# A change to a kernel

A Trainium2 kernel in Tile. Each change is traced through the code before it is run; then its result is given, and at the end why.

## The inputs

From the reference program:

~~~python
D_MODEL = 2048
BATCH = 1
SEQ = 256
DEPTH = 2
D_GROUP = D_MODEL // 2
HEAD_DIM = 128
N_MLSTM = D_GROUP // HEAD_DIM
RWKV_HEAD = 64
N_RWKV = D_GROUP // RWKV_HEAD
N_RET = D_GROUP // HEAD_DIM
N_GDN = D_GROUP // HEAD_DIM
RWKV_DECAY_RANK = max(32, int(round(1.8 * D_GROUP ** 0.5 / 32)) * 32)
RWKV_AAA_RANK = RWKV_DECAY_RANK
RWKV_GATE_RANK = max(32, int(round(0.6 * D_GROUP ** 0.8 / 32)) * 32)
CONV_WIDTH = 4
CHUNK = 64
D_FF = ((8 * D_MODEL + 767) // 768) * 256
ALPHA = (2 * DEPTH) ** 0.25
BETA = (8 * DEPTH) ** -0.25
LN_EPS = 1e-5
RWKV_LN_EPS = 64e-5
ROPE_BASE = 10000.0
RET_GAMMA_BASE = 5.0
A_SIZES = (D_GROUP, D_GROUP, D_GROUP, D_GROUP, N_MLSTM, N_MLSTM)
B_SIZES = (D_GROUP, D_GROUP, D_GROUP, RWKV_DECAY_RANK, RWKV_AAA_RANK, RWKV_GATE_RANK)
C_SIZES = (D_GROUP, D_GROUP, D_GROUP, D_GROUP)
D_SIZES = (D_GROUP, D_GROUP, D_GROUP, D_GROUP, N_GDN, N_GDN)
A_COLS = sum(A_SIZES)
B_COLS = sum(B_SIZES)
C_COLS = sum(C_SIZES)
D_COLS = sum(D_SIZES)
~~~

The reference program's inputs, by name, type and shape:

~~~text
x: float32 [1, 256, 2048]
c: float32 [1, 2048]
positions: int32 [1, 256]
ada_w: float32 [2, 2, 2048, 6144]
ada_b: float32 [2, 2, 6144]
ln_g: float32 [2, 2, 2048]
ln_b: float32 [2, 2, 2048]
ab_w_in: float32 [1, 2048, 7472]
ab_w_out: float32 [1, 2048, 2048]
mlstm_conv_w: float32 [1, 4, 2048]
mlstm_gate_b: float32 [1, 16]
mlstm_norm_g: float32 [1, 1024]
rwkv_mu: float32 [1, 3360]
rwkv_w0: float32 [1, 1024]
rwkv_w2: float32 [1, 64, 1024]
rwkv_a0: float32 [1, 1024]
rwkv_a2: float32 [1, 64, 1024]
rwkv_g2: float32 [1, 160, 1024]
rwkv_k_k: float32 [1, 1024]
rwkv_k_a: float32 [1, 1024]
rwkv_r_k: float32 [1, 1024]
rwkv_ln_g: float32 [1, 1024]
rwkv_ln_b: float32 [1, 1024]
cd_w_in: float32 [1, 2048, 8208]
cd_w_out: float32 [1, 2048, 2048]
ret_norm_g: float32 [1, 1024]
gdn_conv_w: float32 [1, 4, 3072]
gdn_a_log: float32 [1, 8]
gdn_dt_bias: float32 [1, 8]
gdn_norm_g: float32 [1, 1024]
ffn_w_gate: float32 [2, 2048, 5632]
ffn_w_up: float32 [2, 2048, 5632]
ffn_w_down: float32 [2, 5632, 2048]
~~~

## The kernel

This version passes the check below. Parts that the changes do not touch are left out, as marked.

~~~python
import math
from contextlib import ExitStack
import numpy as np
import concourse.bass as bass
from concourse import mybir
F32 = mybir.dt.float32
F32R = mybir.dt.float32r
I32 = mybir.dt.int32
AF = mybir.ActivationFunctionType
ALU = mybir.AluOpType
AX = mybir.AxisListType
PSUM = bass.MemoryType.PSUM
DRAM = bass.MemoryType.DRAM
P = 128
T = 256
NT = T // P
D = 2048
KT = D // P
KG = D // 512
# ... lines 20 to 26 left out
LEVELS = (2, 4, 8, 16, 32, 64)
COLS = {}
# ... lines 29 to 34 left out
NCOLS = _n
# ... lines 36 to 42 left out
def constants():
# ... lines 44 to 50 left out
    after = ((u > 63) & (u <= t)).astype(np.float64) - ((u <= 63) & (u > t))
    before = ((u > 63) & (u < t)).astype(np.float64) - ((u <= 63) & (u >= t))
# ... lines 53 to 58 left out
    lev = []
# ... lines 60 to 76 left out
    for cols in columns:
# ... lines 78 to 82 left out
def lay_out(x, c, positions, ada_w, ada_b, ln_g, ln_b, ab_w_in, ab_w_out, mlstm_conv_w, mlstm_gate_b, mlstm_norm_g,
# ... lines 84 to 91 left out
    cols = np.zeros((P, NCOLS), np.float32)
# ... lines 93 to 119 left out
    tiles = sum([span(4 * g, 4) + span(KT + 4 * g, 4) for g in range(KG)], []) + span(2 * KT, KT)
# ... lines 121 to 127 left out
    tiles = sum([span(b0 + 1024 * j + 128 * c, 128) for c in range(8) for j in range(3)], [])
# ... lines 129 to 143 left out
    for l in range(2):
# ... lines 145 to 147 left out
        for n in THIRDS:
            dn.append(blocks(ffn_w_down[l][512 * k0:512 * (k0 + n)], [span(512 * j, 512) for j in range(4)]))
# ... lines 150 to 156 left out
class Trunk:
    def __init__(self, tc, ins, out, stack):
        self.tc, self.nc, self.ins, self.out = tc, tc.nc, ins, out
        def pool(name, bufs, **kw):
            return stack.enter_context(tc.tile_pool(name=name, bufs=bufs, **kw))
        self.fix = pool("fix", 1)
        self.raw_p = pool("raw", 3)
        self.split_p = pool("split", 3)
        self.h_p = pool("hp", 4)
        self.a_p = pool("ap", 5)
# ... lines 167 to 192 stand in the diff
        return self.mix.tile(shape, F32, tag=tag, bufs=bufs, name=self.name("v"))
    def col(self, name, i=0, rows=P, base=0):
        o, w = COLS[name]
        return self.cols[base:base + rows, o + i:o + i + 1]
    def con(self, name, rows=P):
        o, w = CONS[name]
        return self.cons[:rows, o:o + w]
    def setup(self):
        nc, fix = self.nc, self.fix
        self.cols = fix.tile([P, NCOLS], F32, name="cols_sb")
        nc.sync.dma_start(self.cols[:], self.ins["cols"])
        self.cons = fix.tile([P, NCONS], F32, name="cons_sb")
        nc.sync.dma_start(self.cons[:], self.ins["cons"])
        self.ident = self.con("ident")
        self.sc = fix.tile([P, D], F32, name="silu_c")
        nc.sync.dma_start(self.sc[:], self.ins["crow"].to_broadcast([P, D]))
        nc.scalar.activation(self.sc[:], self.sc[:], AF.Silu)
        o = COLS["mu_r"][0]
        self.keep = fix.tile([P, 27], F32, name="one_less_mu")
        nc.vector.tensor_scalar(self.keep[:], self.cols[:, o:o + 27], -1.0, 1.0, ALU.mult, ALU.add)
        self.nkk = fix.tile([P, 16], F32, name="minus_kk")
        nc.vector.tensor_scalar(self.nkk[:, 0:8], self.cols[:, COLS["k_k"][0]:COLS["k_k"][0] + 8], -1.0, None, ALU.mult)
        nc.vector.tensor_scalar(self.nkk[:, 8:16], self.cols[:, COLS["k_a"][0]:COLS["k_a"][0] + 8], -1.0, 1.0, ALU.mult, ALU.add)
        self.rows = fix.tile([P, 32], F32, name="rows_sb")
        nc.sync.dma_start(self.rows[:], self.ins["rows"].to_broadcast([P, 32]))
# ... lines 218 to 223 stand in the diff
            if self.ada_next < 192:
                self.ada_unit(self.ada_next, deep)
                self.ada_next += 1
    def ada_unit(self, u, deep):
# ... lines 228 to 230 left out
        if deep and i % 2:
            w = self.a8([P, D])
# ... lines 233 to 237 left out
        ob = COLS["adab"][0] + 48 * sub
        if i < 32:
# ... lines 240 to 242 left out
            s = slice(4 * g, 4 * g + 4)
            sh, sc, bi = self.sh[:, s], self.ab[:, s], self.ab[:, 16 + 4 * g:20 + 4 * g]
            v.tensor_tensor(sh, m[:, i - 7:i - 3], self.cols[:, ob + i - 7:ob + i - 3], ALU.add)
            v.scalar_tensor_tensor(sc, m[:, i - 3:i + 1], 1.0, self.cols[:, ob + i - 3:ob + i + 1], ALU.add, ALU.add)
            if sub == 0:
                v.tensor_copy(bi, sh)
            else:
                og, ol = COLS["lng"][0] + 16 * (sub - 1) + 4 * g, COLS["lnb"][0] + 16 * (sub - 1) + 4 * g
                v.tensor_tensor(bi, self.cols[:, ol:ol + 4], sc, ALU.mult)
# ... lines 252 to 267 stand in the diff
        return w
    def split(self, src, n, ahead=2000):
        nc = self.nc
        with self.tc.high_priority(offset=ahead):
            w = self.raw(src)
            parts = []
            for i in range(2):
                hi = self.split_p.tile([P, 1024], F32R, tag="hi", name=self.name("hi"))
                lo = self.split_p.tile([P, 1024], F32R, tag="lo", name=self.name("lo"))
                ws = w[:, 2 * n * i:2 * n * (i + 1)]
                nc.scalar.activation(hi[:, :2 * n], ws, AF.Copy)
                nc.vector.tensor_tensor(lo[:, :2 * n], ws, hi[:, :2 * n], ALU.subtract)
                parts.append((hi, lo))
        return parts
    def unit(self, src, n, act, banks, start, stop, ahead=2000):
        parts = self.split(src, n, ahead)
        mm = self.nc.tensor.matmul
        for i in range(2):
            hi, lo = parts[i]
            for t in range(NT):
                ts = slice(P * t, P * t + P)
                for j in range(2):
                    k = 2 * i + j
                    ah, al = act[:, 0, k, ts], act[:, 1, k, ts]
                    wh, wl = hi[:, n * j:n * j + n], lo[:, n * j:n * j + n]
                    o = banks[t][:, :n]
                    first = start and k == 0
                    mm(o, ah, wh, start=first, stop=False)
# ... lines 296 to 302 stand in the diff
            self.fill(ada)
        return banks
    def fill(self, rate):
        self.ada_credit = getattr(self, "ada_credit", 0.0) + rate
        while self.ada_credit >= 0.999 and self.ada_next < self.ada_limit:
            self.ada(1)
            self.ada_credit -= 1.0
    def scaled_into(self, act, k, src, scale):
        self.nc.scalar.activation(act[:, 0, k, :], src, AF.Copy, scale=scale)
# ... lines 312 to 316 left out
    def first_h(self, g):
        nc = self.nc
        act = self.h_p.tile([P, 2, 4, T], F32R, tag="h", name=self.name("h"))
        for k2 in range(2):
            h32 = self.t2([P, 2, T])
            x = self.t2([P, 2, T])
# ... lines 323 to 334 left out
        for _ in range(3):
# ... lines 336 to 420 left out
    def ffn(self, l, x, h):
# ... lines 422 to 424 left out
        rate = 48.0 / 88 if l == 0 else 16.0 / 64
        y = [self.y8([P, D]) for _ in range(NT)]
        stats = [self.tiny([P, 24], "st", 2) for _ in range(NT)]
        j0 = d0 = 0
        for third, m in enumerate(THIRDS):
            a = []
            for j in range(j0, j0 + m):
                u0 = (l * NFB + j) * 8
                banks = self.product([gu[u0 + i] for i in range(4)], 512, h, rate)
                gs = self.q4([P, NT, 512])
                for t in range(NT):
                    nc.scalar.activation(gs[:, t, :], banks[t][:], AF.Silu)
                banks = self.product([gu[u0 + 4 + i] for i in range(4)], 512, h, rate)
                act = self.a8([P, 2, 4, T], F32R)
                for t in range(NT):
                    nc.vector.tensor_tensor(gs[:, t, :], banks[t][:], gs[:, t, :], ALU.mult)
                    b = self.bank()
                    for k in range(4):
                        nc.tensor.transpose(b[:, P * k:P * k + P], gs[:, t, P * k:P * k + P], self.ident)
                    ts = slice(P * t, P * t + P)
                    bv = b[:].rearrange("p (k t) -> p k t", k=4)
# ... lines 446 to 451 stand in the diff
                if third == 0:
                    self.first_sum(y, banks, n)
                elif third == 1:
                    self.next_sum(y, banks, n)
                    self.residual(y, x, n)
                else:
                    self.last_sum(y, banks, n, stats)
# ... lines 459 to 493 stand in the diff
                                     fill=0.0, base=0, channel_multiplier=-1)
    def unit_diagonal(self, x, n):
        self.nc.gpsimd.affine_select(x, x, pattern=[[0, n], [1, P]], compare_op=ALU.not_equal, fill=1.0, base=0, channel_multiplier=-1)
    def shifted(self, out, src, mu, rows=P):
        o = COLS[mu[0]][0] + mu[1] - COLS["mu_r"][0]
        self.nc.scalar.activation(out, src, AF.Copy, scale=self.keep[:rows, o:o + 1])
        self.nc.vector.scalar_tensor_tensor(out[:, 1:T], src[:, 0:T - 1], self.col(*mu, rows=rows), out[:, 1:T], ALU.mult, ALU.add)
    def rwkv_low(self, banks):
        nc = self.nc
        z = self.q4([P, NT, 288])
        self.g16 = self.fix.tile([P, NT, 16], F32, name="gates")
        for t in range(NT):
            nc.scalar.activation(z[:, t, :], banks[t][:, 0:288], AF.Copy)
            nc.vector.tensor_tensor(self.g16[:, t, :], banks[t][:, 288:304], self.rows[:, 0:16], ALU.add)
        lr = self.q4([P, 3, T])
        self.lr = lr
        b = [self.bank(), self.bank()]
        for t in range(NT):
            nc.tensor.transpose(b[0][:64, P * t:P * t + P], z[:, t, 0:64], self.ident)
            nc.tensor.transpose(b[0][:96, T + P * t:T + P * t + P], z[:, t, 64:160], self.ident)
            nc.tensor.transpose(b[1][:, P * t:P * t + P], z[:, t, 160:288], self.ident)
        self.shifted(lr[:64, 0, :], b[0][:64, 0:T], ("mu_w", 0), 64)
        self.shifted(lr[:96, 1, :], b[0][:96, T:2 * T], ("mu_a", 0), 96)
        self.shifted(lr[:, 2, :], b[1][:, 0:T], ("mu_g", 0))
        nc.vector.memset(lr[64:65, 0, :], 1.0)
        nc.scalar.activation(lr[:64, 0, :], lr[:64, 0, :], AF.Tanh)
# ... lines 520 to 541 stand in the diff
        nc = self.nc
        w = self.q4([P, 3, T])
        s = slice(T * i, T * i + T)
# ... lines 545 to 558 stand in the diff
        ct = c % 2
# ... lines 560 to 580 stand in the diff
        rho = B["rho"][:, :, 2 * ct:2 * ct + 2]
        v.tensor_scalar(rho, b[:, T:T + 4].rearrange("p (t h) -> p t h", t=NT), 1e-24, None, ALU.max)
# ... lines 583 to 599 stand in the diff
            nc.tensor.transpose(b[:, T + P * x:T + P * x + P], bk[:, ct, x, 0, :], self.ident)
        nc.scalar.activation(B["vb"][:, 0, :, P * ct:P * ct + P], tok(b[:, 0:T]), AF.Copy)
        nc.scalar.activation(B["bkt"][:, ct], b[:, T:2 * T].rearrange("p (x s) -> p x s", x=2), AF.Copy)
    def rwkv_heads(self, B):
        nc, v = self.nc, self.nc.vector
        mm = nc.tensor.matmul
        ar, bk, rho = B["ar"], B["bk"], B["rho"]
        mk = self.a8([P, 2, 8, P])
        rbkr = self.a8([P, 8, 2, P])
        heads = [(c, h) for c in range(2) for h in range(2)]
        for t in range(NT):
            for c, h in heads:
                r = slice(64 * h, 64 * h + 64)
                j = 4 * t + 2 * c + h
                b = self.bank()
                for x in range(2):
                    mm(b[:, T * x:T * x + T], bk[r, c, x, t, :], ar[r, c, t].rearrange("p x s -> p (x s)"), start=True, stop=True)
                nc.scalar.activation(mk[:, 0, j, :], b[:, 0:P], AF.Copy, scale=rho[:, t, 2 * c + h:2 * c + h + 1])
                nc.scalar.activation(mk[:, 1, j, :], b[:, 2 * P:3 * P], AF.Copy)
                v.tensor_copy(rbkr[:, j], b[:].rearrange("p (k x s) -> p k x s", k=2, x=2)[:, :, 1, :])
            js = slice(4 * t, 4 * t + 4)
# ... lines 621 to 627 stand in the diff
        for t in range(NT):
            xb = self.bank()
            for c, h in heads:
                d = 2 * c + h
                if t and h == 0:
                    mm(xb[:, P * c:P * c + P], ar[:, c, t, 0, :], s0[:, c, :], start=True, stop=False)
                mm(xb[:, 64 * d:64 * d + 64], mk[:, 1, 4 * t + d, :], V[:, t, 64 * d:64 * d + 64], start=t == 0, stop=t == 0 or h == 1)
            x = self.t1([P, T])
            nc.scalar.activation(x[:], xb[:, 0:T], AF.Copy)
            for d in range(4):
                mm(xb[:, T + 64 * d:T + 64 * d + 64], dt[:, 4 * t + d, :], x[:, 64 * d:64 * d + 64], start=True, stop=True)
            sa = self.t1([P, 4, 64])
            v.tensor_tensor(sa[:], xb[:, T:2 * T].rearrange("p (h i) -> p h i", h=4), rho[:, t, :].unsqueeze(2).to_broadcast([P, 4, 64]), ALU.mult)
            for c, h in heads:
                d = 2 * c + h
                o = yb[:, T * t + 64 * d:T * t + 64 * d + 64]
                if t and h == 0:
                    mm(yb[:, T * t + P * c:T * t + P * c + P], ar[:, c, t, 1, :], s0[:, c, :], start=True, stop=False)
                mm(o, rbkr[:, 4 * t + d, 1, :], V[:, t, 64 * d:64 * d + 64], start=t == 0, stop=False)
                mm(o, rbkr[:, 4 * t + d, 0, :], sa[:, d, :], start=False, stop=t == 0 or h == 1)
            if t == 0:
                sb = self.bank()
                for c, h in heads:
                    r, d = slice(64 * h, 64 * h + 64), 2 * c + h
# ... lines 652 to 658 stand in the diff
                    nc.scalar.activation(s0[r, c, 64 * h:64 * h + 64], sb[r, 64 * d:64 * d + 64], AF.Copy, scale=B["scol"][r, c:c + 1])
        mv, rs = self.tiny([P, 8, 2], "mv", 2), self.tiny([P, 8])
        for j in range(8):
            st = self.tiny([P, 6])
            v.bn_stats(st[:], yb[:, 64 * j:64 * j + 64])
            v.bn_aggr(mv[:, j, :], st[:])
        va = self.tiny([P, 8])
        v.tensor_scalar(va[:], mv[:, :, 1], 64e-5, None, ALU.add)
        self.rsqrt(rs[:], va[:], [P, 8])
        v.scalar_tensor_tensor(va[:], mv[:, :, 0], -1.0, rs[:], ALU.mult, ALU.mult)
        yn = self.t2([P, NT, T])
# ... lines 670 to 673 left out
        for c in range(2):
            for t in range(NT):
                nc.tensor.transpose(b[:, T * c + P * t:T * c + P * t + P], yn[:, t, P * c:P * c + P], self.ident)
        gb = self.bank()
        for c in range(2):
            cc = 2 * B["i"] + c
            o = self.t1([P, T])
            nc.scalar.activation(o[:], b[:, T * c:T * c + T], AF.Identity, bias=self.col("rlnb", cc), scale=self.col("rlng", cc))
            v.tensor_tensor(o[:], o[:], B["vb"][:, 1, c, :], ALU.add)
            g = gb[:, T * c:T * c + T]
            mm(g, B["w"][:, 2, P * c:P * c + P], self.lr[:, 2, :], start=True, stop=False)
            mm(g, B["w"][64:96, 1, P * c:P * c + P], self.lr[64:96, 1, :], start=False, stop=True)
            v.tensor_tensor(o[:], g, o[:], ALU.mult)
            self.into(self.yT[2 + cc // 4], slice(0, T), o[:], cc % 4)
# ... lines 688 to 694 stand in the diff
            h.append(self.first_h(g))
            for p in range(4):
                self.unit(srcs[p][g], 304 if p == 0 else 512, h[g], banks[p], g == 0, g == KG - 1, 0)
        return h, banks[:1] + [self.by_tokens(b) for b in banks[1:]]
    def rwkv(self, h, rate, early):
# ... lines 700 to 735 stand in the diff
                out = outs[i + j]
                nc.scalar.activation(out, o[:] if len(out.shape) == 2 else o[:].rearrange("p (t s) -> p t s", t=NT), AF.Silu)
    def heads_out(self, src, act, gname, tile0):
        nc = self.nc
        for i in range(0, 4, 2):
            b = self.bank()
            for j in range(2):
                for t in range(NT):
                    nc.tensor.transpose(b[:, T * j + P * t:T * j + P * t + P], src[:, t, P * (i + j):P * (i + j) + P], self.ident)
            for j in range(2):
                self.scaled_into(act, i + j, b[:, T * j:T * j + T], self.col(gname, tile0 + i + j))
    def mlstm_gates(self):
        nc, v, fix = self.nc, self.nc.vector, self.fix
        f = self.g16[:, :, 8:16]
        self.lf = fix.tile([P, NT, 8], F32, name="log_f")
        sp = self.tiny([P, NT, 8])
# ... lines 752 to 755 left out
        for t in range(NT):
            nc.tensor.transpose(b[:8, P * t:P * t + P], self.g16[:, t, 0:8], self.ident)
            nc.tensor.transpose(b[:8, T + P * t:T + P * t + P], self.lf[:, t, :], self.ident)
# ... lines 759 to 769 left out
    def mlstm_weights(self, h):
        nc = self.nc
        mm = nc.tensor.matmul
# ... lines 773 to 775 left out
        L = self.t1([P, NT, P])
        for t in range(NT):
            nc.gpsimd.tensor_scalar(L[:, t, :], sl, self.lf[:, t, h:h + 1], None, ALU.mult)
        b = self.bank()
        e = self.ident[:8, h:h + 1].to_broadcast([8, P])
        mm(b[:, 0:T], L[:, 0, :], tro, start=True, stop=False)
        mm(b[:, P:T], self.lf[:, 1, h:h + 1].to_broadcast([P, P]), tr, start=False, stop=False)
        mm(b[:, 0:T], e, self.mneg[:], start=False, stop=True)
        mm(b[:, T:T + P], L[:, 1, :], tr, start=True, stop=False)
        mm(b[:, T:T + P], e, self.mneg[:, P:T], start=False, stop=True)
        E = self.t2([P, 3, P])
# ... lines 787 to 795 left out
    def mlstm_group(self, g, w, h, rate):
        nc, v = self.nc, self.nc.vector
        mm = nc.tensor.matmul
# ... lines 799 to 805 stand in the diff
        for t, b in enumerate(product(2)):
            nc.scalar.activation(so[:, t, :], b[:], AF.Sigmoid)
        va = self.q4([P, NT, 4, P + 1])
        nc.gpsimd.memset(va[:, :, :, P:P + 1], 1.0)
        for t, b in enumerate(product(3)):
            nc.scalar.activation(va[:, t, :, 0:P], b[:].rearrange("p (h d) -> p h d", h=4), AF.Copy)
        nm = self.q4([P, NT, 4, P + 1])
        st = self.tiny([P, NT, 4, 2], "mv", 2)
        for j in range(4):
            E = self.mlstm_weights(4 * g + j)
            b = self.scores(qt[:, j, :], kt[:, j, :])
# ... lines 817 to 819 left out
            mm(b[:, 0:n], E[:, 0, :], va[:, 0, j, :], start=True, stop=True)
            mm(b[:, n:2 * n], E[:, 1, :], va[:, 0, j, :], start=True, stop=False)
            mm(b[:, n:2 * n], E[:, 2, :], va[:, 1, j, :], start=False, stop=True)
            nc.scalar.activation(nm[:, :, j, :], b[:, 0:2 * n].rearrange("p (t d) -> p t d", t=NT), AF.Copy)
            for t in range(NT):
                s6 = self.tiny([P, 6])
                v.bn_stats(s6[:], nm[:, t, j, 0:P])
                v.bn_aggr(st[:, t, j, :], s6[:])
        hs = slice(4 * g, 4 * g + 4)
# ... lines 829 to 842 left out
        self.yT[g] = self.a8([P, 2, 4, T], F32R)
        self.heads_out(so, self.yT[g], "mng", 4 * g)
    def gdn_gates(self, banks):
        nc, v, fix = self.nc, self.nc.vector, self.fix
        shape = [P, NT, 8]
# ... lines 848 to 866 left out
    def gdn_group(self, g, product, rest):
        nc, v = self.nc, self.nc.vector
        mm = nc.tensor.matmul
        hs = slice(4 * g, 4 * g + 4)
# ... lines 871 to 873 left out
        vt = self.q4([P, 4, T])
        self.conv(product(), [vt[:, j, :] for j in range(4)], "gconv", 16 + 4 * g)
        b = self.bank()
        for j in range(4):
            sq = self.t2([P, NT, 2, P])
            nc.scalar.activation(sq[:], kq[:, j], AF.Square)
            for t in range(NT):
                for x in range(2):
                    o = 8 * x + 4 * t + j
                    mm(b[:, o:o + 1], sq[:, t, x, :], self.con("ones")[:, 0:1], start=True, stop=True)
        shape = [P, NT, 4]
        ss = self.tiny([P, 2, NT, 4])
        rn = self.tiny([P, 2, NT, 4], "rn", 2)
        v.tensor_scalar(ss[:], b[:, 0:16].rearrange("p (x t h) -> p x t h", x=2, t=NT), 1e-6, None, ALU.add)
        self.rsqrt(rn[:].rearrange("p x t h -> p (x t h)"), ss[:].rearrange("p x t h -> p (x t h)"), [P, 16])
        nk, wt, wn = (self.tiny(shape, n, 2) for n in ("nk", "wt", "wn"))
        v.tensor_tensor(nk[:], ss[:, 0], rn[:, 0], ALU.mult)
        v.tensor_tensor(wt[:], rn[:, 0], rn[:, 0], ALU.mult)
        v.tensor_tensor(wt[:], wt[:], self.beta[:, :, hs], ALU.mult)
        v.tensor_scalar(wn[:], wt[:], -1.0, None, ALU.mult)
        xv = self.q4([P, NT, 4, P])
        for t in range(NT):
            b = self.bank()
# ... lines 897 to 903 stand in the diff
        nc.scalar.activation(ktok[:], b[:].rearrange("p (h d) -> p h d", h=4), AF.Copy)
        ma = self.a8([P, 2, 8, P])
        sl, tr = self.con("sl"), self.con("tr")
# ... lines 907 to 913 stand in the diff
            nc.scalar.activation(gam[:], gb[:].rearrange("p (h s) -> p h s", h=4), AF.Exp)
            for i in range(0, 4, 2):
                b = self.bank()
                for j in range(2):
                    mm(b[:, T * j:T * j + T], kq[:, i + j, t, 0, :], kq[:, i + j, t].rearrange("p x s -> p (x s)"), start=True, stop=True)
                bv = b[:].rearrange("p (j x s) -> p j x s", j=2, x=2)
                for j in range(2):
                    v.scalar_tensor_tensor(ma[:, 0, 4 * t + i + j, :], bv[:, j, 0, :], wn[:, t, i + j:i + j + 1], gam[:, i + j, :], ALU.mult, ALU.mult)
                v.tensor_tensor(ma[:, 1, 4 * t + i:4 * t + i + 2, :], bv[:, :, 1, :], gam[:, i:i + 2, :], ALU.mult)
            js = slice(4 * t, 4 * t + 4)
# ... lines 924 to 930 stand in the diff
        o = self.q4([P, NT, 4, P])
        S = None
        for t in range(NT):
            if t:
                b = self.bank()
                for j in range(4):
                    mm(b[:, P * j:P * j + P], kq[:, j, t, 0, :], S[:, j, :], start=True, stop=True)
                for j in range(4):
                    ng = self.tiny([P, 1])
                    v.tensor_scalar(ng[:], self.egc[:, 1, 4 * g + j:4 * g + j + 1], -1.0, None, ALU.mult)
                    v.scalar_tensor_tensor(xv[:, t, j, :], b[:, P * j:P * j + P], ng[:], xv[:, t, j, :], ALU.mult, ALU.add)
                b = self.bank()
                for j in range(4):
                    mm(b[:, P * j:P * j + P], kq[:, j, t, 1, :], S[:, j, :], start=True, stop=True)
                v.tensor_tensor(o[:, t], four(b), bc(self.egc[:, 1, hs]), ALU.mult)
            b = self.bank()
            for j in range(4):
                mm(b[:, P * j:P * j + P], dt[:, 4 * t + j, :], xv[:, t, j, :], start=True, stop=True)
            wv = self.t2([P, 4, P])
            v.tensor_tensor(wv[:], four(b), bc(wt[:, t, :]), ALU.mult)
            b = self.bank()
            for j in range(4):
                mm(b[:, P * j:P * j + P], ma[:, 1, 4 * t + j, :], wv[:, j, :], start=True, stop=True)
            if t:
                v.tensor_tensor(o[:, t], four(b), o[:, t], ALU.add)
            else:
                nc.scalar.activation(o[:, t], four(b), AF.Copy)
                v.tensor_tensor(wv[:], wv[:], bc(self.egc[:, 2, hs]), ALU.mult)
# ... lines 959 to 968 stand in the diff
        v.tensor_tensor(x[:], rn[:, 1], rn[:, 1], ALU.mult)
        v.tensor_tensor(x[:], x[:], ms[:], ALU.mult)
        v.tensor_scalar(x[:], x[:], 1.0 / (DH * DH), 1e-6, ALU.mult, ALU.add)
        self.rsqrt(s[:], x[:], shape)
# ... lines 973 to 978 left out
        self.yT[2 + g] = self.a8([P, 2, 4, T], F32R)
        self.heads_out(sz, self.yT[2 + g], "gdng", 4 * g)
    def rotations(self):
        nc, v = self.nc, self.nc.vector
        pi = self.fix.tile([P, NT], I32, name="positions")
        nc.sync.dma_start(pi[:], self.ins["pos"])
        pf = self.fix.tile([P, NT], F32, name="positions_f")
        v.tensor_copy(pf[:], pi[:])
        self.cos = self.fix.tile([P, NT, 64], F32, name="cos")
        self.sin = self.fix.tile([P, NT, 64], F32, name="sin")
        a, k = self.t1([P, NT, 64]), self.t1([P, NT, 64])
        for t in range(NT):
            v.tensor_scalar(a[:, t, :], self.con("freq"), pf[:, t:t + 1], None, ALU.mult)
        magic = 1.5 * 2.0 ** 23
        v.tensor_scalar(k[:], a[:], 1.0 / (2.0 * math.pi), magic, ALU.mult, ALU.add)
# ... lines 994 to 997 left out
        for c in (c1, c2, c3):
            v.scalar_tensor_tensor(a[:], k[:], -c, a[:], ALU.mult, ALU.add)
        v.tensor_scalar(a[:], a[:], math.pi, -math.pi, ALU.min, ALU.max)
        nc.scalar.activation(self.sin[:], a[:], AF.Sin)
        v.scalar_tensor_tensor(a[:], a[:], -1.0, a[:], ALU.mult, ALU.max)
        v.tensor_scalar(a[:], a[:], -1.0, math.pi / 2, ALU.mult, ALU.add)
# ... lines 1004 to 1029 stand in the diff
        nc, v = self.nc, self.nc.vector
        mm = nc.tensor.matmul
        qt = self.rotated(product())
        kt = self.rotated(product())
        sg = self.q4([P, NT, 512])
        for t, b in enumerate(product()):
            nc.scalar.activation(sg[:, t, :], b[:], AF.Silu)
        vv = self.q4([P, NT, 512])
        for t, b in enumerate(product()):
            nc.scalar.activation(vv[:, t, :], b[:], AF.Copy)
        o = self.q4([P, NT, 4, P])
        mv = self.tiny([P, NT, 4, 2], "mv", 2)
        for j in range(4):
            tab = self.t2([P, 384])
            nc.sync.dma_start(tab[:], self.ins["ret"][4 * g + j])
            b = self.scores(qt[:, j, :], kt[:, j, :])
            v.tensor_tensor(tab[:], b[:, 0:384], tab[:], ALU.mult)
            b = self.bank()
            d = slice(P * j, P * j + P)
            mm(b[:, 0:P], tab[:, 0:P], vv[:, 0, d], start=True, stop=True)
            mm(b[:, P:T], tab[:, P:T], vv[:, 0, d], start=True, stop=False)
            mm(b[:, P:T], tab[:, T:T + P], vv[:, 1, d], start=False, stop=True)
# ... lines 1052 to 1064 left out
        self.yT[g] = self.a8([P, 2, 4, T], F32R)
        self.heads_out(sg, self.yT[g], "retng", 4 * g)
    def mixer_ab(self, h, rate, early):
        self.yT = {}
        self.rwkv(h, rate, early)
        self.mlstm_gates()
        for g in range(2):
            self.mlstm_group(g, self.ins["w_ab"], h, rate)
    def mixer_cd(self, h, rate):
        self.yT = {}
        w = self.ins["w_z0"]
        self.gdn_gates(self.product([w[i] for i in range(KG)], 272, h, rate))
        self.rotations()
        w = self.ins["w_cd"]
        at = [0]
        def product():
            u = at[0]
            at[0] += KG
            return self.product([w[u + i] for i in range(KG)], 512, h, rate)
        def z23():
            w = self.ins["w_z1"]
            for t, b in enumerate(self.product([w[i] for i in range(KG)], 256, h, rate)):
                self.nc.scalar.activation(self.sz[0][:, t, T:2 * T], b[:, 0:T], AF.Silu)
        def z47():
            self.sz.append(self.q4([P, NT, 512]))
            for t, b in enumerate(product()):
                self.nc.scalar.activation(self.sz[1][:, t, :], b[:], AF.Silu)
        self.gdn_group(0, product, z23)
        self.gdn_group(1, product, z47)
        for g in range(2):
# ... lines 1095 to 1100 stand in the diff
            for n in range(4):
                u = 8 * half + 2 * n
                banks = self.product([w[u], w[u + 1]], 512, acts, 0.0)
                if half == 0:
                    self.first_sum(y, banks, n)
                    self.residual(y, x, n)
                else:
                    self.last_sum(y, banks, n, stats)
        return self.norm(y, stats, sub)
def body(tc, ins, out):
    with ExitStack() as stack:
        k = Trunk(tc, ins, out, stack)
        k.setup()
        k.ada_limit = 32
# ... lines 1115 to 1121 stand in the diff
        k.mixer_cd(h, 48.0 / 64)
        x, h = k.mix_out(ins["o_cd"], x, 2)
        k.ffn(1, x, h)
OUT = "y_out"
def kernel(**inputs):
# ... lines 1127 to 1131 left out
    ins = {k: nc.dram_tensor(k, a.shape, mybir.dt.from_np(a.dtype), kind="ExternalInput").ap() for k, a in arrays.items()}
    out = nc.dram_tensor(OUT, (T, D), F32, kind="ExternalOutput").ap()
# ... lines 1134 to 1136 left out
    return r.results[0][OUT].reshape(1, T, D)
~~~

## The check

Each version is built for the chip and then run in the instruction-level simulator with its race detector on. The run must end, and the outputs must be finite and agree with the reference within bounds. A version can fail by a data race, a semaphore race, a deadlock, NaN or inf, wrong values, a read of memory that it has not written, or a refusal by the build. The simulator fills memory that was never written with NaN and refuses most reads of bytes that still belong to an earlier tile. Tile gives a tile its slot at its first write; tiles of one tag take their slots in the order in which the code first writes them, while other ready work may be reordered; a deadlock over slots is found when the kernel is built.

## Change 1, to the kernel above

~~~diff
--- before.py
+++ after.py
@@ -167,26 +167,27 @@
         self.y_p = pool("yp", 3)
         self.mix = pool("mix", 1)
         self.ps_g = pool("psg", 4, space=PSUM)
-        self.ps_m = pool("psm", 4, space=PSUM)
+        self.ps_m = pool("psm", 3, space=PSUM)
+        self.ps_c = pool("psc", 1, space=PSUM)
         self.dram = pool("scratch", 1, space=DRAM)
         self.n = 0
     def name(self, s):
         self.n += 1
         return f"{s}_{self.n}"
-    def bank(self, gemm=False):
-        if gemm:
-            return self.ps_g.tile([P, 512], F32, tag="g", name=self.name("g"))
-        return self.ps_m.tile([P, 512], F32, tag="m", name=self.name("m"))
+    def bank(self, kind="m"):
+        return {"g": self.ps_g, "c": self.ps_c, "m": self.ps_m}[kind].tile([P, 512], F32, tag=kind, name=self.name(kind))
     def a8(self, shape, dt=F32):
         return self.a_p.tile(shape, dt, tag="a", name=self.name("a"))
     def y8(self, shape):
         return self.y_p.tile(shape, F32, tag="y", name=self.name("y"))
     def q4(self, shape):
-        return self.mix.tile(shape, F32, tag="q4", bufs=5, name=self.name("q"))
+        return self.mix.tile(shape, F32, tag="q4", bufs=7, name=self.name("q"))
     def t2(self, shape):
-        return self.mix.tile(shape, F32, tag="t2", bufs=4, name=self.name("t"))
+        return self.mix.tile(shape, F32, tag="t2", bufs=3, name=self.name("t"))
     def t1(self, shape):
-        return self.mix.tile(shape, F32, tag="t1", bufs=5, name=self.name("s"))
+        return self.mix.tile(shape, F32, tag="t1", bufs=4, name=self.name("s"))
+    def f1(self, shape):
+        return self.mix.tile(shape, F32, tag="f1", bufs=3, name=self.name("f"))
     def own(self, shape, tag, bufs):
         return self.mix.tile(shape, F32, tag=tag, bufs=bufs, name=self.name(tag))
     def tiny(self, shape, tag="tiny", bufs=12):
@@ -218,6 +219,7 @@
         self.sh = fix.tile([P, 32], F32, name="shift_scale")
         self.ab = fix.tile([P, 32], F32, name="affine")
         self.mod = fix.tile([P, 48], F32, name="modulation")
+        self.g1 = fix.tile([P, 16], F32, name="one_and_gate")
         self.ada_next = 0
     def ada(self, count, deep=False):
         for _ in range(count):
@@ -252,16 +254,17 @@
                 v.tensor_tensor(bi, bi, sh, ALU.add)
                 v.tensor_tensor(sc, self.cols[:, og:og + 4], sc, ALU.mult)
             return
-        if i == 32:
-            self.gate = self.y8([P, D])
         if i % 4 == 3:
-            g1 = self.tiny([P, 4])
-            v.scalar_tensor_tensor(g1[:], m[:, i - 3:i + 1], 1.0, self.cols[:, ob + i - 3:ob + i + 1], ALU.add, ALU.add)
-            b = self.bank()
+            v.scalar_tensor_tensor(self.g1[:, i - 35:i - 31], m[:, i - 3:i + 1], 1.0, self.cols[:, ob + i - 3:ob + i + 1], ALU.add, ALU.add)
+    def gate_rows(self):
+        gate = self.y8([P, D])
+        for n in range(4):
+            b = self.bank("c")
             for j in range(4):
-                nc.tensor.matmul(b[:, P * j:P * j + P], g1[:, j:j + 1].to_broadcast([P, P]), self.ident, start=True, stop=True)
-            o = P * (i - 35)
-            nc.scalar.activation(self.gate[:, o:o + 512], b[:], AF.Copy)
+                k = 4 * n + j
+                self.nc.tensor.matmul(b[:, P * j:P * j + P], self.g1[:, k:k + 1].to_broadcast([P, P]), self.ident, start=True, stop=True)
+            self.nc.scalar.activation(gate[:, 512 * n:512 * n + 512], b[:], AF.Copy)
+        return gate
     def raw(self, src):
         w = self.raw_p.tile([P, 2048], F32, tag="raw", name=self.name("raw"))
         self.nc.sync.dma_start(w[:, :src.shape[-1]], src)
@@ -296,7 +299,7 @@
                     mm(o, ah, wl, start=False, stop=False)
                     mm(o, al, wh, start=False, stop=stop and k == 3)
     def product(self, srcs, n, acts, ada=0.0):
-        banks = [self.bank(True) for _ in range(NT)]
+        banks = [self.bank("g") for _ in range(NT)]
         m = len(srcs)
         for i, s in enumerate(srcs):
             self.unit(s, n, acts[i], banks, i == 0, i == m - 1)
@@ -446,6 +449,8 @@
                     nc.scalar.activation(act[:, 0, :, ts], bv, AF.Copy)
                     nc.vector.tensor_tensor(act[:, 1, :, ts], bv, act[:, 0, :, ts], ALU.subtract)
                 a.append(act)
+            if third == 1:
+                self.gate = self.gate_rows()
             for n in range(4):
                 u0 = l * 44 + d0 + n * m
                 banks = self.product([dn[u0 + i] for i in range(m)], 512, a, 0.0)
@@ -459,35 +464,42 @@
             j0 += m
             d0 += 4 * m
         return self.norm(y, stats, sub)
-    def inverses(self, mt):
+    def inverses(self, mt, dd):
         nc, v = self.nc, self.nc.vector
-        dd = self.a8([P, 2, 8, P])
         d, dt = dd[:, 0], dd[:, 1]
-        m2 = self.con("m2").unsqueeze(1).to_broadcast([P, 4, P])
-        for i in range(2):
+        halves = [slice(0, 4), slice(4, 8)]
+        m2, m2t = (self.con(n).unsqueeze(1).to_broadcast([P, 4, P]) for n in ("m2", "m2t"))
+        four = lambda x: x.rearrange("p (h t) -> p h t", h=4)
+        for hs in halves:
             b = self.bank()
             for j in range(4):
-                nc.tensor.transpose(b[:, P * j:P * j + P], mt[:, 4 * i + j, :], self.ident)
-            v.tensor_tensor(d[:, 4 * i:4 * i + 4, :], b[:].rearrange("p (h t) -> p h t", h=4), m2, ALU.mult)
-        nc.gpsimd.tensor_tensor(dt, mt, self.con("m2t").unsqueeze(1).to_broadcast([P, 8, P]), ALU.mult)
+                nc.tensor.transpose(b[:, P * j:P * j + P], mt[:, hs.start + j, :], self.ident)
+            v.tensor_tensor(d[:, hs, :], four(b[:]), m2, ALU.mult)
+            nc.gpsimd.tensor_tensor(dt[:, hs, :], mt[:, hs, :], m2t, ALU.mult)
         lev = self.con("lev")
-        for n, b in enumerate(LEVELS):
-            dv = d.rearrange("p h (n two b) -> p h n two b", two=2, b=b)
-            pb = self.bank()
-            for j in range(8):
-                nc.tensor.matmul(pb[:, 64 * j:64 * j + 64], mt[:, j, :], dv[:, j, :, 0, :], start=True, stop=True)
-            p = self.own([P, 8, 64], "P", 1)
-            v.tensor_tensor(p[:], pb[:].rearrange("p (h s) -> p h s", h=8),
-                            lev[:, 64 * n:64 * n + 64].unsqueeze(1).to_broadcast([P, 8, 64]), ALU.mult)
-            qb = self.bank()
-            for j in range(8):
-                nc.tensor.matmul(qb[:, 64 * j:64 * j + 64], dt[:, j, :], p[:, j, :], start=True, stop=True)
-            v.tensor_tensor(dv[:, :, :, 0, :], qb[:].rearrange("p (h n b) -> p h n b", h=8, b=b), dv[:, :, :, 0, :], ALU.add)
-            for i in range(2):
-                tb = self.bank()
+        for n, size in enumerate(LEVELS):
+            dv = d.rearrange("p h (n two b) -> p h n two b", two=2, b=size)
+            mask = lev[:, 64 * n:64 * n + 64].unsqueeze(1).to_broadcast([P, 4, 64])
+            b, p = [], []
+            for hs in halves:
+                x = self.bank()
                 for j in range(4):
-                    nc.tensor.transpose(tb[:, P * j:P * j + P], d[:, 4 * i + j, :], self.ident)
-                nc.scalar.activation(dt[:, 4 * i:4 * i + 4, :], tb[:].rearrange("p (h t) -> p h t", h=4), AF.Copy)
+                    nc.tensor.matmul(x[:, 64 * j:64 * j + 64], mt[:, hs.start + j, :], dv[:, hs.start + j, :, 0, :], start=True, stop=True)
+                b.append(x)
+            for x in b:
+                p.append(self.own([P, 4, 64], "P", 2))
+                v.tensor_tensor(p[-1][:], four(x[:, 0:256]), mask, ALU.mult)
+            for hs, x, y in zip(halves, b, p):
+                for j in range(4):
+                    nc.tensor.matmul(x[:, 256 + 64 * j:320 + 64 * j], dt[:, hs.start + j, :], y[:, j, :], start=True, stop=True)
+            for hs, x in zip(halves, b):
+                o = dv[:, hs, :, 0, :]
+                v.tensor_tensor(o, x[:, 256:512].rearrange("p (h n b) -> p h n b", h=4, b=size), o, ALU.add)
+            for hs in halves:
+                x = self.bank()
+                for j in range(4):
+                    nc.tensor.transpose(x[:, P * j:P * j + P], d[:, hs.start + j, :], self.ident)
+                nc.scalar.activation(dt[:, hs, :], four(x[:]), AF.Copy)
         return dt
     def keep_upper(self, x, dims, strict):
         self.nc.gpsimd.affine_select(x, x, pattern=[[0, n] for n in dims] + [[1, P]], compare_op=ALU.is_gt if strict else ALU.is_ge,
@@ -520,22 +532,20 @@
         nc.scalar.activation(lr[64:96, 1, :], lr[64:96, 1, :], AF.Sigmoid)
         nc.scalar.activation(lr[:, 2, :], lr[:, 2, :], AF.Sigmoid)
     def by_tokens(self, banks):
-        zt = []
-        for t in range(NT):
-            z = self.own([P, 512], "zt", 6)
-            self.nc.scalar.activation(z[:], banks[t][:], AF.Copy)
-            zt.append(z)
+        zt = self.q4([P, NT, 512])
+        for t in range(NT):
+            self.nc.scalar.activation(zt[:, t, :], banks[t][:], AF.Copy)
         return zt
     def rwkv_tiles(self, zt, block):
         nc = self.nc
         for i in range(0, 4, 2):
-            b = self.bank()
+            b = self.bank("c")
             for j in range(2):
                 for t in range(NT):
-                    nc.tensor.transpose(b[:, T * j + P * t:T * j + P * t + P], zt[t][:, P * (i + j):P * (i + j) + P], self.ident)
+                    nc.tensor.transpose(b[:, T * j + P * t:T * j + P * t + P], zt[:, t, P * (i + j):P * (i + j) + P], self.ident)
             for j in range(2):
                 c, what = divmod(4 * block + i + j, 3)
-                m = self.own([P, T], "z", 4)
+                m = self.own([P, T], "z", 6)
                 self.shifted(m[:], b[:, T * j:T * j + T], (("mu_r", "mu_k", "mu_v")[what], c))
                 self.rkv[c, what] = m
     def rwkv_batch(self, i):
@@ -545,14 +555,14 @@
         nc.sync.dma_start(w[:65, 0, :], self.ins["lw"][:, s])
         nc.sync.dma_start(w[:96, 1, :], self.ins["la"][:, s])
         nc.sync.dma_start(w[:, 2, :], self.ins["lg"][:, s])
-        b = self.bank()
+        b = self.bank("c")
         for t in range(NT):
             nc.tensor.matmul(b[:, T * t:T * t + T], self.lr[:65, 0, P * t:P * t + P], w[:65, 0, :], start=True, stop=True)
-        sg = self.t2([P, NT, T])
+        sg = self.own([P, NT, T], "b2", 3)
         nc.scalar.activation(sg[:], b[:].rearrange("p (t c) -> p t c", t=NT), AF.Sigmoid)
         arbk = self.y8([P, 2, 2, 2, 256])
         return dict(i=i, w=w, sg=sg, ar=arbk[:, 0].rearrange("p c t (x s) -> p c t x s", x=2),
-                    bk=arbk[:, 1].rearrange("p c x (t s) -> p c x t s", t=2), vb=self.q4([P, 2, 2, T]), bkt=self.t2([P, 2, 2, P]),
+                    bk=arbk[:, 1].rearrange("p c x (t s) -> p c x t s", t=2), vb=self.q4([P, 2, 2, T]), bkt=self.own([P, 2, 2, P], "b2", 3),
                     rho=self.tiny([P, NT, 4], "rho", 2), scol=self.tiny([P, 2], "scol", 2))
     def rwkv_front(self, B, c):
         nc, v = self.nc, self.nc.vector
@@ -560,21 +570,21 @@
         rm, km, vm = (self.rkv.pop((c, j)) for j in range(3))
         tok = lambda x: x.rearrange("p (t s) -> p t s", t=NT)
         ar, bk, w = B["ar"], B["bk"], B["w"]
-        b = self.bank()
+        b = self.bank("c")
         for t in range(NT):
             nc.tensor.matmul(b[:, T * t:T * t + T], B["sg"][:, t, P * ct:P * ct + P], self.con("cum"), start=True, stop=True)
         gg = self.own([P, NT, 2, P], "gg", 1)
         bv = b[:].rearrange("p (t x s) -> p t x s", t=NT, x=2)
         nc.scalar.activation(gg[:], bv, AF.Exp)
-        gi = self.t1([P, NT, P])
+        gi = self.f1([P, NT, P])
         nc.scalar.activation(gi[:], bv[:, :, 0, :], AF.Exp, scale=-1.0)
         v.reciprocal(B["scol"][:, ct:ct + 1], gg[:, 1, 1, 0:1])
         v.tensor_tensor(B["scol"][:, ct:ct + 1], B["scol"][:, ct:ct + 1], gg[:, 0, 0, P - 1:P], ALU.mult)
-        b = self.bank()
+        b = self.bank("c")
         nc.tensor.matmul(b[:, 0:T], w[:64, 1, P * ct:P * ct + P], self.lr[:64, 1, :], start=True, stop=True)
-        a = self.t1([P, T])
+        a = self.f1([P, T])
         nc.scalar.activation(a[:], b[:, 0:T], AF.Sigmoid, bias=self.col("a0", c))
-        sq = self.t1([P, T])
+        sq = self.f1([P, T])
         nc.scalar.activation(sq[:], km[:], AF.Square, scale=self.col("k_k", c))
         for t in range(NT):
             nc.tensor.matmul(b[:, T + 2 * t:T + 2 * t + 2], sq[:, P * t:P * t + P], self.con("hsel"), start=True, stop=True)
@@ -583,17 +593,17 @@
         v.reciprocal(rho, rho)
         v.scalar_tensor_tensor(ar[:, ct, :, 0, :], tok(km[:]), self.nkk[:, c:c + 1], gg[:, :, 1, :], ALU.mult, ALU.mult)
         v.tensor_tensor(ar[:, ct, :, 1, :], tok(rm[:]), gg[:, :, 0, :], ALU.mult)
-        kp = self.t1([P, T])
+        kp = self.f1([P, T])
         v.tensor_scalar(kp[:], a[:], self.col("k_a", c), self.nkk[:, 8 + c:9 + c], ALU.mult, ALU.add)
         v.tensor_tensor(kp[:], kp[:], km[:], ALU.mult)
         v.tensor_tensor(bk[:, ct, 1], tok(kp[:]), gi[:], ALU.mult)
         v.scalar_tensor_tensor(a[:], km[:], self.col("k_k", c), a[:], ALU.mult, ALU.mult)
         v.tensor_tensor(bk[:, ct, 0], tok(a[:]), gi[:], ALU.mult)
         v.scalar_tensor_tensor(kp[:], rm[:], self.col("r_k", c), kp[:], ALU.mult, ALU.mult)
-        b = self.bank()
+        b = self.bank("c")
         nc.tensor.matmul(b[:, 0:T], self.con("bones"), kp[:], start=True, stop=True)
         v.tensor_tensor(B["vb"][:, 1, ct, :], b[:, 0:T], vm[:], ALU.mult)
-        b = self.bank()
+        b = self.bank("c")
         for t in range(NT):
             nc.tensor.transpose(b[:, P * t:P * t + P], vm[:, P * t:P * t + P], self.ident)
         for x in range(2):
@@ -621,7 +631,7 @@
             self.keep_upper(mk[:, :, js, :], [2, 4], True)
             self.unit_diagonal(mk[:, 0, js, :], 4)
             self.keep_upper(rbkr[:, js], [4, 2], False)
-        dt = self.inverses(mk[:, 0])
+        dt = self.inverses(mk[:, 0], self.y8([P, 2, 8, P]))
         V = B["vb"][:, 0]
         yb = self.bank()
         s0 = None
@@ -652,7 +662,7 @@
                     o = sb[:, 64 * d:64 * d + 64]
                     mm(o, B["bkt"][:, c, 1, :], V[:, 0, 64 * d:64 * d + 64], start=True, stop=False)
                     mm(o, B["bkt"][:, c, 0, :], sa[:, d, :], start=False, stop=True)
-                s0 = self.own([P, 2, P], "s0", 1)
+                s0 = self.t1([P, 2, P])
                 nc.gpsimd.memset(s0[:], 0.0)
                 for c, h in heads:
                     r, d = slice(64 * h, 64 * h + 64), 2 * c + h
@@ -688,7 +698,7 @@
     def first_products(self):
         w, low = self.ins["w_ab"], self.ins["w_low"]
         srcs = [[low[i] for i in range(KG)]] + [[w[4 * b + i] for i in range(KG)] for b in range(3)]
-        banks = [[self.bank(p < 2) for _ in range(NT)] for p in range(4)]
+        banks = [[self.bank(k) for k in kinds] for kinds in ("gg", "gg", "mm", "mc")]
         h = []
         for g in range(KG):
             self.ada(8, True)
@@ -700,36 +710,34 @@
         self.rkv = {}
         self.rwkv_low(early[0])
         w = self.ins["w_ab"]
+        tokens = early[1:]
         B = None
-        c = 0
-        for blk in range(6):
-            zt = early[1 + blk] if blk < 3 else self.by_tokens(self.product([w[4 * blk + i] for i in range(KG)], 512, h, rate))
-            self.rwkv_tiles(zt, blk)
-            while c < 8 and 3 * c + 2 < 4 * blk + 4:
-                if c % 2 == 0:
-                    B = self.rwkv_batch(c // 2)
+        c = made = 0
+        for i in range(4):
+            while len(tokens) < (3, 3, 5, 6)[i]:
+                blk = len(tokens)
+                tokens.append(self.by_tokens(self.product([w[4 * blk + k] for k in range(KG)], 512, h, rate)))
+            B = self.rwkv_batch(i)
+            for c in (2 * i, 2 * i + 1):
+                while 4 * made < 3 * c + 3:
+                    self.rwkv_tiles(tokens[made], made)
+                    made += 1
                 self.rwkv_front(B, c)
-                if c % 2:
-                    if c // 2 % 2 == 0:
-                        self.yT[2 + c // 4] = self.a8([P, 2, 4, T], F32R)
-                    self.rwkv_heads(B)
-                c += 1
+            if i % 2 == 0:
+                self.yT[2 + i // 2] = self.a8([P, 2, 4, T], F32R)
+            self.rwkv_heads(B)
     def conv(self, banks, outs, wname, tile0):
         nc, v = self.nc, self.nc.vector
-        zt = []
-        for t in range(NT):
-            z = self.own([P, 512], "zt", 6)
-            nc.scalar.activation(z[:], banks[t][:], AF.Copy)
-            zt.append(z)
+        zt = self.by_tokens(banks)
         for i in range(0, 4, 2):
-            b = self.bank()
+            b = self.bank("c")
             for j in range(2):
                 for t in range(NT):
-                    nc.tensor.transpose(b[:, T * j + P * t:T * j + P * t + P], zt[t][:, P * (i + j):P * (i + j) + P], self.ident)
+                    nc.tensor.transpose(b[:, T * j + P * t:T * j + P * t + P], zt[:, t, P * (i + j):P * (i + j) + P], self.ident)
             for j in range(2):
                 z = b[:, T * j:T * j + T]
                 c = 4 * (tile0 + i + j)
-                o = self.t1([P, T])
+                o = self.f1([P, T])
                 nc.scalar.activation(o[:], z, AF.Copy, scale=self.col(wname, c + 3))
                 for d in (1, 2, 3):
                     v.scalar_tensor_tensor(o[:, d:T], z[:, 0:T - d], self.col(wname, c + 3 - d), o[:, d:T], ALU.mult, ALU.add)
@@ -799,7 +807,8 @@
         def product(i):
             u = 4 * (6 + 4 * g + i)
             return self.product([w[u + j] for j in range(KG)], 512, h, rate)
-        qt, kt = self.q4([P, 4, T]), self.q4([P, 4, T])
+        qk = self.y8([P, 2, 4, T])
+        qt, kt = qk[:, 0], qk[:, 1]
         self.conv(product(0), [qt[:, j, :] for j in range(4)], "mconv", 4 * g)
         self.conv(product(1), [kt[:, j, :] for j in range(4)], "mconv", 8 + 4 * g)
         so = self.q4([P, NT, 512])
@@ -897,7 +906,7 @@
             for j in range(4):
                 nc.tensor.transpose(b[:, P * j:P * j + P], vt[:, j, P * t:P * t + P], self.ident)
             v.tensor_tensor(xv[:, t], b[:].rearrange("p (h d) -> p h d", h=4), nk[:, t, :].unsqueeze(2).to_broadcast([P, 4, P]), ALU.mult)
-        ktok = self.t2([P, 4, P])
+        ktok = self.own([P, 4, P], "b2", 3)
         b = self.bank()
         for j in range(4):
             nc.tensor.transpose(b[:, P * j:P * j + P], kq[:, j, 0, 0, :], self.ident)
@@ -907,7 +916,7 @@
         for t in range(NT):
             gb = self.bank()
             for j in range(4):
-                L = self.own([P, P], "L", 2)
+                L = self.t1([P, P])
                 nc.gpsimd.tensor_scalar(L[:], sl, self.gl[:, t, 4 * g + j:4 * g + j + 1], None, ALU.mult)
                 mm(gb[:, P * j:P * j + P], L[:], tr, start=True, stop=True)
             gam = self.t2([P, 4, P])
@@ -924,7 +933,7 @@
             self.keep_upper(ma[:, 0, js, :], [4], True)
             self.unit_diagonal(ma[:, 0, js, :], 4)
             self.keep_upper(ma[:, 1, js, :], [4], False)
-        dt = self.inverses(ma[:, 0])
+        dt = self.inverses(ma[:, 0], self.a8([P, 2, 8, P]))
         rest()
         bc = lambda x: x.unsqueeze(2).to_broadcast([P, 4, P])
         four = lambda x: x[:].rearrange("p (h d) -> p h d", h=4)
@@ -959,10 +968,10 @@
                 b = self.bank()
                 for j in range(4):
                     mm(b[:, P * j:P * j + P], ktok[:, j, :], wv[:, j, :], start=True, stop=True)
-                S = self.t2([P, 4, P])
+                S = self.own([P, 4, P], "b2", 3)
                 nc.scalar.activation(S[:], four(b), AF.Copy)
         ms, x, s = (self.tiny(shape) for _ in range(3))
-        junk = self.own([P, P], "L", 2)
+        junk = self.t1([P, P])
         for t in range(NT):
             for j in range(4):
                 nc.scalar.activation(junk[:], o[:, t, j, :], AF.Square, accum_out=ms[:, t, j:j + 1])
@@ -1004,26 +1013,25 @@
         nc.scalar.activation(self.cos[:], a[:], AF.Sin)
     def rotated(self, banks):
         nc, v = self.nc, self.nc.vector
-        rt = []
+        rt = self.q4([P, NT, 4, 2, 64])
         for t in range(NT):
             z = banks[t][:].rearrange("p (h x d) -> p h x d", h=4, x=2)
-            r = self.own([P, 4, 2, 64], "zt", 6)
+            r = rt[:, t]
             cs = self.cos[:, t, :].unsqueeze(1).to_broadcast([P, 4, 64])
             sn = self.sin[:, t, :].unsqueeze(1).to_broadcast([P, 4, 64])
-            u, w = self.t1([P, 4, 64]), self.t1([P, 4, 64])
+            u, w = self.f1([P, 4, 64]), self.f1([P, 4, 64])
             v.tensor_tensor(r[:, :, 0, :], z[:, :, 0, :], cs, ALU.mult)
             v.tensor_tensor(u[:], z[:, :, 1, :], sn, ALU.mult)
             v.tensor_tensor(r[:, :, 1, :], z[:, :, 0, :], sn, ALU.mult)
             v.tensor_tensor(w[:], z[:, :, 1, :], cs, ALU.mult)
             nc.gpsimd.tensor_tensor(r[:, :, 0, :], r[:, :, 0, :], u[:], ALU.subtract)
             nc.gpsimd.tensor_tensor(r[:, :, 1, :], r[:, :, 1, :], w[:], ALU.add)
-            rt.append(r)
         out = self.q4([P, 4, T])
         for i in range(0, 4, 2):
-            b = self.bank()
+            b = self.bank("c")
             for j in range(2):
                 for t in range(NT):
-                    nc.tensor.transpose(b[:, T * j + P * t:T * j + P * t + P], rt[t][:, i + j].rearrange("p x d -> p (x d)"), self.ident)
+                    nc.tensor.transpose(b[:, T * j + P * t:T * j + P * t + P], rt[:, t, i + j].rearrange("p x d -> p (x d)"), self.ident)
             nc.scalar.activation(out[:, i:i + 2, :], b[:].rearrange("p (j t) -> p j t", j=2), AF.Copy)
         return out
     def retention_group(self, g, product):
@@ -1095,6 +1103,7 @@
             self.retention_group(g, product)
     def mix_out(self, w, x, sub):
         y = [self.y8([P, D]) for _ in range(NT)]
+        self.gate = self.gate_rows()
         stats = [self.tiny([P, 24], "st", 2) for _ in range(NT)]
         for half in range(2):
             acts = [self.yT[2], self.yT[3]] if half == 0 else [self.yT[0], self.yT[1]]
@@ -1115,7 +1124,7 @@
         h, early = k.first_products()
         x = ins["x"]
         k.ada_limit = 80
-        k.mixer_ab(h, 48.0 / 43, early)
+        k.mixer_ab(h, 48.0 / 44, early)
         x, h = k.mix_out(ins["o_ab"], x, 0)
         x, h = k.ffn(0, x, h)
         k.ada_limit = 176
~~~

### Trace

1. The hunks, in order.
- Pools: `psm` 4 to 3 banks, new `psc` of 1 bank (tag "c"); `q4` 5 to 7, `t2` 4 to 3, `t1` 5 to 4, new `f1` with 3 slots.
- `setup`: new fixed tile `g1` [P,16].
- `ada_unit` writes `self.g1`; the gate build moves into `gate_rows` (tag "y", bank "c").
- `product`: `bank("g")`, same pool.
- `ffn`: `gate_rows()` at `third == 1`.
- `inverses`: takes `dd`, works in halves, tag "P" [P,4,64] with 2 slots.
- `by_tokens`: one `q4` tile in place of two "zt" tiles; `rwkv_tiles` uses bank "c", "z" 4 to 6.
- `rwkv_batch`: bank "c"; `sg`, `bkt` move to "b2" (3 slots).
- `rwkv_front`: banks "c"; `gi`, `a`, `sq`, `kp` move to `f1`.
- `rwkv_heads`: `dd` from `y8`; `s0` from `t1`.
- `first_products`: banks "gg","gg","mm","mc".
- `rwkv`: loop reordered.
- `conv`, `rotated`: `q4`, `f1`, bank "c".
- `mlstm_group`: `qt`, `kt` in one `y8` tile.
- `gdn_group`: `ktok`, `S` to "b2"; `L`, `junk` to `t1`; `dd` from `a8`.
- `mix_out`: `gate_rows()`; rate 48/43 to 48/44.

2. PSUM. 4+3+1 = 8 banks, the count per partition in the Trainium skill, "PSUM — Partial Sum Buffer". `first_products` takes 4 "g", 3 "m" and 1 "c" together, each pool exactly full. `by_tokens` frees the banks of p = 1, 2, 3, so `rwkv_low` finds two "m" banks.

3. SBUF per partition. Added: `q4` two slots of 2·4·129·4 = 4128 B, `f1` 3 KiB, "z" 2 KiB, "b2" 6 KiB, about 19 KiB. Removed: "zt" 12 KiB, `t2` 2, `t1` 1, "s0" 1, "L" 1, so 17 KiB. "P" goes from 1×2 KiB to 2×1 KiB. Growth is about 2 KiB; the total cannot be formed because some allocations are left out.

4. Is `g1` written before each `gate_rows`, and not overwritten? Sublayer s owns units 48s..48s+47, and i = 35, 39, 43, 47 write columns 0:4 to 12:16. `mixer_ab` makes 3 + 8 = 11 products of 4 fills, 44 in all, before and after the change. 44·48/44 = 48 credits, and the 0.999 threshold absorbs rounding, so units 32..79 are traced before `mix_out`. The limit 80 stops at i = 31 of sublayer 1, so `g1` still holds the gate of sublayer 0. The old 43 gave surplus that the limit capped.

5. `ffn(0)`. It has 88 fills at 48/88, so NFB = 11 (D_FF = 5632). With the starting credit near 0, units 80..95 need 16·88/48 = 29.3, that is 30 fills. `gate_rows` is called after the up-products of thirds 0 and 1. `THIRDS` is left out; any split with at least 4 blocks in the first two parts gives 32 fills or more. The next `g1` write is unit 131, which needs 52 credits, while the loop yields 48. The line that sets the limit for `ffn(0)` is not printed. In `mixer_cd`, units 128..175 fill `g1` for sublayer 2. In `ffn(1)` at rate 16/64, 16 units need at most 64 fills, which are 8 blocks: a split 4+4+3 meets this. The old code already read `self.gate` in `residual` at `third == 1`, which required the same count at the same point.

6. Tag "y", 3 slots.
- `rwkv`: `arbk` and `dd` are 2 per batch; the next `arbk` makes 3.
- `mlstm_group`: `qk` is [P,2,4,T], 8 KiB, the slot size.
- `mix_out`: y0, y1 and `gate` make 3. All `qk`, `arbk` readers precede `mix_out`, and the gate's readers end at half 1.
- `ffn`: y0, y1, then `gate`. The previous y tiles are read in `norm`, which is left out.
- `gdn_group`: `kq`'s allocation is left out.
No printed cycle appears.

7. `q4` in `rwkv`, 7 slots. The three token tiles, `z` and `lr` make 5; `z` frees after its transposes.
- i=0: `w`, `vb` bring the count to 6 (tok0-2, lr, w, vb). c=0 needs `4*made >= 3` and reads tok0; c=1 needs 6 and reads tok1.
- i=1: c=2 needs 9 and reads tok2; c=3 needs 12, met at made = 3.
- i=2: `tokens` grows to 5; c=4 needs 15 (block 3), c=5 needs 18 (block 4).
- i=3: 6 tokens; c=6 needs 21 (block 5), c=7 needs 24.
Every `tokens[made]` exists, and every wait points to an earlier reader. `tokens = early[1:]` is a fresh list.

8. "z", 6 slots. Block 0 makes 4 tiles and c=0 pops 3, leaving 1. Block 1 gives 5, leaving 2. Block 2 gives 6, the peak, which fits; c=2 and c=3 empty it. Blocks 3..5 repeat the pattern.

9. Can the single "c" bank close a cycle in `rwkv_front`? Bank 1 is read by `gg` and `gi`. Bank 2 is read by `a` and `rho`; its second write needs `sq`. `gi`, `a`, `sq` fill the three `f1` slots. `kp` waits for `sq`, whose readers are the "hsel" matmuls into bank 2, already held. Bank 3 needs `kp` and the release of bank 2, both earlier in program order. Bank 4 waits on the `vb` product alone. `rwkv_tiles` and `conv` drain each bank before taking the next.

10. "b2", 3 slots. `sg` and `bkt` make 2 per batch; `sg` frees after the second front, `bkt` in the heads. In `gdn_group`, `ktok` and `S` make 2, both filled by ScalarE before being read.

11. `inverses` with three "m" banks. Two banks `x` are live; `yb` is taken after the call. Columns 0:256 are read into `p` before the second matmuls write 256:512, each with start and stop set, so cleared written-bits lose no partial sum. The `dv` update of a half follows its first matmuls through `p`. The view has 4 heads × 64 columns at every `size`. Each VectorE instruction has one PSUM input, and the GpSimd product reads SBUF only.

12. `rwkv_heads` banks: `xb` (t=0), then `yb`, then `sb` make 3. `xb` at t=1 takes the slot of the first `xb`. After the loop, `b` and `gb` join `yb`; the lines allocating `b` are left out.

13. `t1`, 4 slots. t=0 holds `x`, `sa`, `s0`; t=1 adds `x`, and the second `sa` takes a freed slot. `s0` [P,2,P] is 1 KiB, zeroed by `memset` before its reads. `L` and `junk` are short-lived.

14. `t2`, 3 slots. `first_h` holds `h32` and `x`; `gdn_group` now holds `gam` or `wv` only. `q4` in `retention_group` peaks at qt, kt, sg, vv, o, which is 5, plus a transient `rt`. In `rotated`, `u` and `w` use 2 of 3 `f1` slots, and both halves of `r` are written before the transposes.

15. Weighing. No printed line yields a fault. The riskiest new access is the read of `self.g1` in `gate_rows` during `mix_out`, closed by `k.mixer_ab(h, 48.0 / 44, early)` with 44 fills and `k.ada_limit = 80`. The residual risks are the 2 KiB of SBUF growth and a slot cycle through lines left out. The version is expected to pass.

Verdict before the run: it passes the check (chance of passing: 66 in 100).

### Result

The version passed the check.

## Why change 1 passed

A near version deadlocked:

~~~text
DeadlockException: Deadlock detected!
Tile c_177_955 (needed by I-956, InstMatmult from kernel.py::575) is waiting for a slot of tag 'c' of pool 'psc' (bufs=1); all of that tag's slots are held by c_174_944.
Tile z_176_952 (needed by I-953, InstActivation from kernel.py::511) is waiting for a slot of tag 'z' of pool 'mix' (bufs=4); all of that tag's slots are held by z_161_892, z_172_938, z_173_941, z_175_949.
Tile g_537_2833 (needed by I-2845, InstMatmult from kernel.py::298) is waiting for a slot of tag 'g' of pool 'psg' (bufs=4); all of that tag's slots are held by g_369_1962, g_370_1963, g_396_2116, g_397_2117.
[cut]
~~~

From that version to this one:

~~~diff
--- before.py
+++ after.py
@@ -184,5 +184,5 @@
         return self.mix.tile(shape, F32, tag="q4", bufs=7, name=self.name("q"))
     def t2(self, shape):
-        return self.mix.tile(shape, F32, tag="t2", bufs=4, name=self.name("t"))
+        return self.mix.tile(shape, F32, tag="t2", bufs=3, name=self.name("t"))
     def t1(self, shape):
         return self.mix.tile(shape, F32, tag="t1", bufs=4, name=self.name("s"))
@@ -546,5 +546,5 @@
             for j in range(2):
                 c, what = divmod(4 * block + i + j, 3)
-                m = self.own([P, T], "z", 4)
+                m = self.own([P, T], "z", 6)
                 self.shifted(m[:], b[:, T * j:T * j + T], (("mu_r", "mu_k", "mu_v")[what], c))
                 self.rkv[c, what] = m
@@ -907,5 +907,5 @@
                 nc.tensor.transpose(b[:, P * j:P * j + P], vt[:, j, P * t:P * t + P], self.ident)
             v.tensor_tensor(xv[:, t], b[:].rearrange("p (h d) -> p h d", h=4), nk[:, t, :].unsqueeze(2).to_broadcast([P, 4, P]), ALU.mult)
-        ktok = self.t2([P, 4, P])
+        ktok = self.own([P, 4, P], "b2", 3)
         b = self.bank()
         for j in range(4):
@@ -969,5 +969,5 @@
                 for j in range(4):
                     mm(b[:, P * j:P * j + P], ktok[:, j, :], wv[:, j, :], start=True, stop=True)
-                S = self.t2([P, 4, P])
+                S = self.own([P, 4, P], "b2", 3)
                 nc.scalar.activation(S[:], four(b), AF.Copy)
         ms, x, s = (self.tiny(shape) for _ in range(3))
~~~

The tightest place is tag "z" beside the single "c" bank, and `m = self.own([P, T], "z", 6)` keeps it right.

`rwkv_tiles` holds its `self.bank("c")` until both `shifted` calls have written their "z" tiles. A "z" slot frees only after `rwkv_front` has read the tile, and the last readers of `rm`, `km` and `vm` need results from later "c" banks. A wait for a "z" slot inside `rwkv_tiles` is therefore a cycle when only a later `rwkv_front` can free that slot. The rule comes from the code and the message.

Each block makes 4 tiles and each front pops 3. The live count is 4 at block 0, 1+4 = 5 at block 1 and 2+4 = 6 at block 2, so six slots fit exactly. Five slots would close the same cycle at block 2 (not run).

The near version had 4 slots and stopped at block 1. By the numbering, `z_161_892` is likely the leftover of block 0, and `z_172_938`, `z_173_941`, `z_175_949` the first three tiles of block 1. `z_176_952` waits for a slot while its source `c_174_944` stays held, and `c_177_955`, the first bank of `rwkv_front` (line 575 is its first matmul), waits for that bank. The "g" wait is likely downstream. Tile found this while building, so no program resulted.

The earlier kernel also had 4 "z" slots, but `rwkv_front` could take another of the four `psm` banks.

On a chip. No chip run of this version is shown, and a pass in the simulator leaves that open.

The trace in hindsight. Step 8 decided it: live "z" counts 4, 5, 6 against 6 slots. It did not tie that count to the single "c" bank; step 9's claim that `rwkv_tiles` drains each bank holds only because of step 8. Step 15 ranked `g1` riskiest, while the near run points at "z".

Step 14 is false in "holds `gam` or `wv` only": `sq = self.t2([P, NT, 2, P])` makes a third `t2` user in `gdn_group`. Step 5 is false in "units 128..175 fill `g1` for sublayer 2": sublayer 2 ends at unit 143, so only units 131, 135, 139 and 143 write `g1`, and units 144..175 are i = 0..31 of sublayer 3.

Step 5 rested on left-out lines (`THIRDS`, `residual`, the limits for `ffn(0)` and `ffn(1)`), as did steps 3, 6 and 12. The pass settles the SBUF space, the slot cycles through unseen lines and the timing of `g1` for the build and the simulator.

To carry over. When a change moves a producer and its consumer onto a PSUM tag with one slot, count by hand the peak of live tiles in every tag that is written while that bank is held. The tag's slots must cover the peak wherever freeing them needs the same bank.
